# A change to a kernel

A Trainium2 kernel in raw Bass for eight cores. Each change is traced through the code before it is run; then its result is given, and at the end why.

## The inputs

From the reference program:

~~~python
D_MODEL = 1024
BATCH = 8
SEQ = 8192
DEPTH = 1
DEC_BATCH = 2
DEC_SEQ = 8192
PAST_LEN = 128
GRID_W = 64
N_HEADS = 8
HEAD_DIM = 64
D_ATTN = N_HEADS * HEAD_DIM
D_CONV = 512
CONV_W = 3
WIN_ROWS_MAX = 8
WIN_COLS = 16
COL_BLOCK = 16
KEY_COL_BLOCK = COL_BLOCK + WIN_COLS
N_COL_BLOCKS = GRID_W // COL_BLOCK
N_BRANCHES = 2
D_IN_PROJ = 3 * D_ATTN + 3 * D_CONV + N_BRANCHES * D_MODEL
D_FF = ((8 * D_MODEL + 3 * 256 - 1) // (3 * 256)) * 256
RMS_EPS = 1e-6
NEG_INF = -1e30
kernel_name = "hybrid_natten_shortconv_encoder"
def setup_inputs(seed: int = 0) -> dict:
    key = jax.random.key(seed)
    ks = jax.random.split(key, 16)
    f32 = jnp.float32
    n = lambda k, shape, s: jax.random.normal(k, shape, f32) * s
    return {
        "x_prompt": n(ks[0], (BATCH, SEQ, D_MODEL), 1.0),
        "x_sample": n(ks[1], (DEC_BATCH, DEC_SEQ, D_MODEL), 1.0),
        "norm_mix_g": 1.0 + n(ks[2], (DEPTH, D_MODEL), 0.02),
        "w_in": n(ks[3], (DEPTH, D_MODEL, D_IN_PROJ), D_MODEL ** -0.5),
        "b_gate": n(ks[4], (DEPTH, N_BRANCHES * D_MODEL), 0.02),
        "rpb": n(ks[5], (DEPTH, N_HEADS, 2 * WIN_ROWS_MAX - 1, 2 * WIN_COLS - 1), 0.5),
        "conv_w": n(ks[6], (DEPTH, CONV_W, D_CONV), CONV_W ** -0.5),
        "w_attn_branch": n(ks[7], (DEPTH, D_ATTN, D_MODEL), D_ATTN ** -0.5),
        "w_conv_branch": n(ks[8], (DEPTH, D_CONV, D_MODEL), D_CONV ** -0.5),
        "w_out": n(ks[9], (DEPTH, D_MODEL, D_MODEL), D_MODEL ** -0.5),
        "norm_ffn_g": 1.0 + n(ks[10], (DEPTH, D_MODEL), 0.02),
        "w_ffn_in": n(ks[11], (DEPTH, D_MODEL, 2 * D_FF), D_MODEL ** -0.5),
        "w_ffn_down": n(ks[12], (DEPTH, D_FF, D_MODEL), D_FF ** -0.5),
        "norm_final_g": 1.0 + n(ks[13], (D_MODEL,), 0.02),
    }
~~~

## The kernel

This version passes the check below. Parts that the changes do not touch are left out, as marked.

~~~python
import math
import numpy as np
from contextlib import ExitStack
import concourse.bass as bass
import concourse.mybir as mybir
from concourse.bass_utils import run_bass_kernel_spmd
F32 = mybir.dt.float32
BF16 = mybir.dt.bfloat16
AF = mybir.ActivationFunctionType
ALU = mybir.AluOpType
D = 1024
DA = 512
DC = 512
DFF = 2816
NH = 8
GW = 64
NCORES = 8
EPS = 1e-6
NEG = -30000.0
NSLOT = 5
class Res:
    __slots__ = ("name", "w", "r")
    def __init__(self, name):
        self.name = name
        self.w = None
        self.r = {}
class Op:
    __slots__ = ("eng", "fn", "deps", "key", "val", "need", "dma")
class Sched:
    ENGS = ("sp", "pe", "act", "dve", "pool")
    def __init__(self):
        self.q = {e: [] for e in self.ENGS}
        self.dma_cnt = {}
    def op(self, eng, fn, R=(), W=(), dma=None):
        o = Op()
        o.eng, o.fn, o.dma = eng, fn, dma
        o.need = dma is not None
        o.key = dma if dma is not None else eng
        o.val = 0
        if dma is not None:
            self.dma_cnt[dma] = self.dma_cnt.get(dma, 0) + 1
            o.val = 16 * self.dma_cnt[dma]
        deps = {}
        def add(d, raw):
            if d is None or d is o:
                return
            if d.dma is None and o.dma is None and d.eng == eng:
                if eng == "pe" or not raw:
                    return
            deps[id(d)] = d
        for r in R:
            add(r.w, True)
        for r in W:
            add(r.w, False)
            for x in r.r.values():
                add(x, False)
        o.deps = list(deps.values())
        for d in o.deps:
            d.need = True
        for r in R:
            r.r[eng if dma is None else ("d", id(o))] = o
        for r in W:
            r.w = o
            r.r = {}
        self.q[eng].append(o)
        return o
    def barrier_op(self, eng, deps):
        o = Op()
        o.eng, o.fn, o.dma, o.need, o.key, o.val = eng, None, None, False, eng, 0
        o.deps = list(deps)
        for d in o.deps:
            d.need = True
        self.q[eng].append(o)
        return o
    def finalize(self):
        for e in self.ENGS:
            c = 0
            for o in self.q[e]:
                if o.dma is None and o.need and o.fn is not None:
                    c += 1
                    o.val = c
    def emit(self, eng, handle, sems):
        waited = {}
        for o in self.q[eng]:
            for d in o.deps:
                if waited.get(d.key, 0) < d.val:
                    handle.wait_ge(sems[d.key], d.val)
                    waited[d.key] = d.val
            if o.fn is None:
                continue
            ins = o.fn(handle)
            if o.need:
                ins.then_inc(sems[o.key], 16 if o.dma is not None else 1)
def chunk_masks(NB, RS, total_rows):
    RC = NB * 8
    out = {}
    for b in range(1, NB + 1):
        for i in range(4):
            for o in range(-3, 4):
                some = np.zeros((2, 2), bool)
                every = np.ones((2, 2), bool)
                for core in range(NCORES):
                    r0 = core * RC + 8 * (b - 1) + 2 * i
                    for qr in range(2):
                        r = (r0 + qr) % RS
                        seq = (r0 + qr) // RS
                        rs = min(max(r - 4, 0), RS - 8)
                        for kr in range(2):
                            kx = r0 + 2 * o + kr
                            ok = 0 <= kx < total_rows and kx // RS == seq and rs <= kx % RS < rs + 8
                            some[qr, kr] |= ok
                            every[qr, kr] &= ok
                out[b, i, o] = (some, every)
    return out
def bias_columns(masks):
    out = {}
    for (b, i, o), (some, every) in masks.items():
        if some.any() and not every.all():
            for qr in range(2):
                if some[qr].any() or some[0].any():
                    out[b, i, o, qr] = len(out)
    return out
def slots_of(i):
    ol = [-2, -1, 0, 1, 2]
    if i == 0:
        ol = ol + [3]
    if i == 3:
        ol = [-3] + ol
    return sorted(ol)
def build_program(NB, RS, total_rows):
    nc = bass.Bass("TRN2", target_bir_lowering=False)
    NBT = NB + 2
    S = Sched()
    masks = chunk_masks(NB, RS, total_rows)
    bcol = bias_columns(masks)
    def din(name, shape, dt=F32):
        return nc.dram_tensor(name, list(shape), dt, kind="ExternalInput").ap()
# ... lines 138 to 154 left out
    y_d = nc.dram_tensor("y", [NB * 512, D], F32, kind="ExternalOutput").ap()
    s_win = nc.dram_tensor("s_win", [10, 128, 8, 512], BF16).ap()
    s_wbr = nc.dram_tensor("s_wbr", [2, 128, 8, 512], BF16).ap()
    s_wout = nc.dram_tensor("s_wout", [2, 128, 8, 512], BF16).ap()
    s_wfi = nc.dram_tensor("s_wfi", [11, 128, 8, 2, 256], BF16).ap()
    s_wfd = nc.dram_tensor("s_wfd", [2, 128, 22, 512], BF16).ap()
    s_x1 = nc.dram_tensor("s_x1", [4, 128, D], F32).ap()
    es = ExitStack()
    with es:
        def sb(name, shape, dt):
            return es.enter_context(nc.sbuf_tensor("sb_" + name, list(shape), dt))
# ... lines 166 to 196 left out
        NXN = 4
        xntm = [sb(f"xntm{i}", [128, D], BF16) for i in range(NXN)]
        xntmR = [Res(f"xntm{i}") for i in range(NXN)]
        xw = sb("xw", [128, 4, D], F32)
        xwR = [Res(f"xw{i}") for i in range(4)]
        qT = sb("qT", [128, 4, 2, 512], BF16)
        qTR = Res("qT")
        NTMP = 4
# ... lines 205 to 224 left out
        NST = 8
# ... lines 226 to 229 left out
        ps = es.enter_context(nc.psum_tensor("ps", [128, 4096], F32))
        bankR = [Res(f"bank{i}") for i in range(8)]
        def bank(k):
            return ps[:, k * 512:(k + 1) * 512]
        def bank_bf(k):
            return ps[:, k * 512:(k + 1) * 512].bitcast(BF16)
        SB0, PV0 = 4, 6
        cnt = {"mm": 0, "tp": 0, "st": 0, "tmp": 0, "xn": 0, "pe": 0, "at": 0}
        def turn(what, n):
            k = cnt[what] % n
            cnt[what] += 1
            return k
        def next_mm():
            return turn("mm", 4)
        def cload(dst, src, key, res):
            S.op("sp", lambda e, d=dst, s=src: e.dma_start(out=d, in_=s), W=[res], dma=key)
        def const_loads():
            for n, (dst, src) in enumerate(((rbias, rb_d), (bg16, bg16_d), (cw, cw_d), (cm, cm_d), (cvt, cv_d))):
                cload(dst[:, :], src, f"c{n}", partR[n])
            cload(gffn[:, :], gffn_d, "c5", gainR["ffn"])
            cload(gfin[:, :], gfin_d, "c6", gainR["fin"])
        partR = [Res(f"part{n}") for n in range(5)]
        def memsets():
            S.op("dve", lambda e: e.memset(negh[:, :], -0.5), W=[neghR])
            S.op("dve", lambda e: e.memset(pH[:, :], 0.0), W=[pHR])
            for i in range(3):
                S.op("dve", lambda e, i=i: e.memset(vv[i][:, :, :, 64:65], 1.0), W=vR[i])
            S.op("dve", lambda e: e.memset(qT[:, :, :, :], 0.0), W=[qTR])
        def const_work():
            cm3 = cm[:, :].rearrange("p (b t) -> p b t", t=2)
            for c in range(4):
                S.op("dve", lambda e, c=c: e.tensor_scalar(out=w0m[:, c, :], in0=cm3[:, :, 0], scalar1=cw[:, c * 3:c * 3 + 1],
                                                            scalar2=None, op0=ALU.mult), R=partR, W=[constR])
                S.op("dve", lambda e, c=c: e.tensor_scalar(out=w2m[:, c, :], in0=cm3[:, :, 1], scalar1=cw[:, c * 3 + 2:c * 3 + 3],
                                                            scalar2=None, op0=ALU.mult), R=partR, W=[constR])
            S.op("dve", lambda e: e.tensor_scalar(out=bg16[:, :], in0=bg16[:, :], scalar1=0.5, scalar2=None, op0=ALU.mult),
                 R=partR, W=[constR])
        wgR = {}
        def cast(gk, dst, src):
            if gk not in wgR:
                wgR[gk] = Res("wg")
            S.op("pool", lambda e: e.dma_start(out=dst, in_=src), W=[wgR[gk]], dma="wg_" + "_".join(str(x) for x in gk))
        def kp(ap):
            return ap.rearrange("(k p) w -> p k w", p=128)
        def cast_group(gk):
# ... lines 275 to 277 left out
            elif gk[0] == "win":
                g = gk[1]
                dst = s_win[g].rearrange("p k (u w) -> p k u w", u=2)
                for u in range(2):
                    c0 = 3072 + u * 1024 + (g - 6) * 256
                    cast(gk, dst[:, :, u, :], kp(w_in_d[:, c0:c0 + 256]))
            elif gk[0] == "wbr":
                for u, wd in ((0, w_ab_d), (1, w_cb_d)):
# ... lines 286 to 288 left out
            elif gk[0] == "wfi":
                for u in range(2):
                    c0 = u * DFF + gk[1] * 256
                    cast(gk, s_wfi[gk[1]][:, :, u, :], kp(w_fi_d[:, c0:c0 + 256]))
            else:
                k0, k1 = KC0[gk[1]][gk[3]], KC0[gk[1]][gk[3] + 1]
                cast(gk, s_wfd[gk[2]][:, k0:k1, :], kp(w_fd_d[k0 * 128:k1 * 128, gk[2] * 512:(gk[2] + 1) * 512]))
        er5 = er[:, :, :].rearrange("p o (h r q) -> p o h r q", h=NH, r=2)
        def er_stage(h):
            if h < 2:
                return mx[:, 4 * h:4 * h + 4, :], [r for c in range(4 * h, 4 * h + 4) for r in mxR[c]]
            if h < 5:
                return zT[h - 2][:, :, :], [zTR[h - 2]]
            return ((aT[:, :, :], aTR), (cT[:, :, :], cTR), (hT[:, 8:12, :], hTR[8:12]))[h - 5]
        def er_head(h):
            buf, res = er_stage(h)
            eg = buf.rearrange("p a b -> p (a b)").bitcast(F32)[:, 0:960].rearrange("p (d q) -> p d q", d=15)
            def load():
                S.op("sp", lambda e: e.dma_start(out=eg, in_=rpbx_d[:, h, :, :]), W=res, dma=f"egh{h}")
            def work():
                S.op("act", lambda e: e.activation(out=eg, in_=eg, func=AF.Exp), R=res, W=res)
                for qr in range(2):
                    for kr in range(2):
                        d0 = 1 + kr - qr
                        p0, p1 = kr * 64, kr * 64 + 64
                        S.op("dve", lambda e, qr=qr, p0=p0, p1=p1, d0=d0: e.tensor_tensor(
                            out=er5[p0:p1, :, h, qr, :], in0=eg[p0:p1, d0:d0 + 13:2, :],
                            in1=cvt[p0:p1, :].unsqueeze(1).to_broadcast([64, 7, 64]), op=ALU.mult),
                            R=res + [partR[4]], W=[erR])
# ... lines 318 to 320 left out
        KVW = [("win", 1), ("win", 2), ("win", 3), ("win", 5)]
        def w_ffn():
            out = []
            for ph in range(2):
                out += [("wfi", ph * NG0 + gi) for gi in range((NG0, NG1)[ph])]
                out += [("wfd", ph, n, s) for n in range(2) for s in range(2)]
            return out
        def w_mixer(b):
            out = [("win", 4), ("wbr", 0), ("win", 6), ("win", 7), ("wbr", 1), ("win", 8), ("win", 9)]
            if 1 < b < NB:
                out += [("win", 0)]
            out += [("wout", 0), ("wout", 1)]
            if 1 < b < NB:
                out += KVW
            return out
        wseq = [("win", 1), ("win", 2), ("win", 0), ("win", 3), ("win", 5)] + [("win", 0)] + KVW + w_mixer(1)
        for b in range(2, NB + 1):
            wseq = wseq + w_mixer(b) + w_ffn()
        wseq = wseq + w_ffn()
        first_use = list(dict.fromkeys(wseq))
        def group_src(gk):
            if gk[0] == "win":
                return s_win[gk[1]].rearrange("p k w -> p (k w)")
            if gk[0] == "wbr":
                return s_wbr[gk[1]].rearrange("p k w -> p (k w)")
            if gk[0] == "wout":
                return s_wout[gk[1]].rearrange("p k w -> p (k w)")
            if gk[0] == "wfi":
                return s_wfi[gk[1]].rearrange("p k u w -> p (k u w)")
            k0, k1 = KC0[gk[1]][gk[3]], KC0[gk[1]][gk[3] + 1]
            return s_wfd[gk[2]][:, k0:k1, :].rearrange("p k w -> p (k w)")
        wstate = {"use": 0, "load": 0, "cast": 0, "cap": 1}
        def cast_upto(n):
            while wstate["cast"] < min(n, len(first_use)):
                cast_group(first_use[wstate["cast"]])
                wstate["cast"] += 1
        def casts_at(u):
            early = (4, 5, 6, 8, 8, 11, 11, 12, 12, 13)
            return early[u] if u < len(early) else 14 + (u - len(early)) * 3 // 4
        def wfill(upto):
            while wstate["load"] < min(upto, len(wseq), wstate["cap"]):
                li = wstate["load"]
                sl = li % NSLOT
                src = group_src(wseq[li])
                cast_upto(first_use.index(wseq[li]) + 1)
                S.op("sp", lambda e, sl=sl, src=src: e.dma_start(out=ring[sl][:, 0:src.shape[1]], in_=src),
                     R=[wgR[wseq[li]]], W=[ringR[sl]], dma=f"ring{sl}")
                wstate["load"] += 1
        def wnext(expect, keep=0):
            cast_upto(casts_at(wstate["use"]))
            u = wstate["use"]
            assert wseq[u] == expect, (wseq[u], expect)
            wfill(u - keep + NSLOT)
            wstate["use"] += 1
            return ring[u % NSLOT], ringR[u % NSLOT]
        waiting = []
        def later(n, fn):
            waiting.append([n, fn])
        def tick():
            due = [w for w in waiting if w[0] <= 1]
            waiting[:] = [[w[0] - 1, w[1]] for w in waiting if w[0] > 1]
            for _, fn in due:
                fn()
        def mm_group(out_ap, bankres, pairs, start=True, stop=True):
            n = len(pairs)
            for k, (l, r, rs) in enumerate(pairs):
                S.op("pe", lambda e, l=l, r=r, k=k: e.matmul(out_ap, l, r, start=(start and k == 0), stop=(stop and k == n - 1),
                                                             skip_group_check=not (start and stop)),
                     R=rs, W=[bankres])
        casting = {"on": True}
        def side_engine():
            return "dve" if casting["on"] else "pool"
        def rstd_of(src_ap, srcR, junk_ap, junkR):
            k = turn("st", NST)
            S.op("act", lambda e: e.activation(out=junk_ap, in_=src_ap, func=AF.Square, accum_out=st[:, k, 0:1]),
                 R=[srcR], W=[junkR, stR[k]])
            S.op("pool", lambda e: e.tensor_scalar(out=st[:, k, 1:2], in0=st[:, k, 0:1], scalar1=1.0 / D, scalar2=EPS,
                                                   op0=ALU.mult, op1=ALU.add), R=[stR[k]], W=[stR[k]])
            S.op("pool", lambda e: e.tensor_tensor(out=st[:, k, 2:3], in0=st[:, k, 1:2], in1=negh[:, 0:1], op=ALU.pow),
                 R=[stR[k], neghR], W=[stR[k]])
            return k
        def norm_tile(src_ap, srcR, gain, gR, lag=2):
            xi = turn("xn", NXN)
            k = rstd_of(src_ap, srcR, xntm[xi][:, :], xntmR[xi])
            def scale():
                S.op("dve", lambda e: e.scalar_tensor_tensor(out=xntm[xi][:, :], in0=src_ap, scalar=st[:, k, 2:3],
                                                             in1=gain[:, :], op0=ALU.mult, op1=ALU.mult),
                     R=[srcR, stR[k], gR], W=[xntmR[xi]])
            if lag:
                later(lag, scale)
            else:
                scale()
            return xi
        def transpose_to(src_tm, srcR, nchunk, dst_ap, dstRs):
            tb = SB0 + turn("tp", 2)
            pb = bank_bf(tb)
            for c in range(nchunk):
                S.op("pe", lambda e, c=c: e.transpose(pb[:, c * 128:(c + 1) * 128], src_tm[:, c * 128:(c + 1) * 128],
                                                      ident[:, :]), R=[srcR, identR], W=[bankR[tb]])
            src3 = pb[:, 0:nchunk * 128].rearrange("p (c t) -> p c t", c=nchunk)
            S.op("dve", lambda e: e.tensor_copy(out=dst_ap, in_=src3), R=[bankR[tb]], W=dstRs)
        xn_of = {}
        def xb(b):
            return (hT, xnT0R) if b == 0 or (b == 3 and guest["on"]) else (xnT[b % 2], xnTR[b % 2])
        def move_in():
            S.op("sp", lambda e: e.dma_start(out=xnT[1][:, :, :], in_=hT[:, 0:8, :]), R=xnT0R, W=xnTR[1], dma="mv")
            guest["on"] = False
        guest = {"on": True}
        def at_of(b):
            return (hT[:, 8:12, :], aT2R) if b == 2 else (aT, aTR)
        aT2R = [Res(f"aT2_{i}") for i in range(4)]
        def pre_load(b, i):
            tok0 = (b * 4 + i) * 128
            q, key = ("sp", "xinh") if casting["on"] else ("pool", "xin")
            S.op(q, lambda e: e.dma_start(out=xin[:, :], in_=x_d[tok0:tok0 + 128, :]), W=[xinR], dma=key)
        def pre_norm(b, i, lag=2):
            xn_of[b, i] = norm_tile(xin[:, :], xinR, gmix, gainR["mix"], lag)
        def pre_tr(b, i):
            xi = xn_of[b, i]
            transpose_to(xntm[xi], xntmR[xi], 8, xb(b)[0][:, 0:8, i * 128:(i + 1) * 128], [xb(b)[1][i]])
        def proj(w3, wr, c, b, t0=0, t1=512):
            bk = next_mm()
            xt, xr = xb(b)
            xr = xr[t0 // 128:(t1 + 127) // 128]
            mm_group(bank(bk)[:, 0:t1 - t0], bankR[bk],
                     [(w3[:, kc, c * 128:(c + 1) * 128], xt[:, kc, t0:t1], [wr] + xr) for kc in range(8)])
            return bk
        def w8(t):
            return t[:, :].rearrange("p (k w) -> p k w", k=8)
        def span_of(b):
            if b == 0:
                return (256, 512), (448, 512)
            if b == NBT - 1:
                return (0, 256), (0, 64)
            return (0, 512), (0, 512)
        def kv_units(blocks):
            ws = {}
            units = []
            def k_unit(b, hc, first):
                ks = b % 3
                t0, t1 = span_of(b)[0]
                if first:
                    ws["k"] = wnext(("win", 1))
                wt, wr = ws["k"]
                bk = proj(w8(wt), wr, hc, b, t0, t1)
                S.op("act", lambda e: e.activation(out=kT[ks][:, hc, t0:t1], in_=bank(bk)[:, 0:t1 - t0], func=AF.Copy),
                     R=[bankR[bk]], W=[kTR[ks]])
            def v_unit(b, i, first):
                ks = b % 3
                xt, xr = xb(b)
                if first:
                    ws["v"] = wnext(("win", 2))
                wt, wr = ws["v"]
                w3 = w8(wt)
                bk = next_mm()
                mm_group(bank(bk), bankR[bk], [(xt[:, kc, i * 128:(i + 1) * 128], w3[:, kc, :], [wr, xr[i]])
                                               for kc in range(8)])
                S.op("dve", lambda e: e.tensor_copy(out=vv[ks][:, i, :, 0:64], in_=bank(bk).rearrange("p (h d) -> p h d", h=NH)),
                     R=[bankR[bk]], W=[vR[ks][i]])
            for b in blocks:
                t0, t1 = span_of(b)[0]
                for hc in range(4):
                    units.append((8 * (t1 - t0) / 512, lambda b=b, hc=hc: k_unit(b, hc, b == blocks[0] and hc == 0)))
            for b in blocks:
                t0, t1 = span_of(b)[0]
                for i in range(t0 // 128, t1 // 128):
                    units.append((8, lambda b=b, i=i, f=(b == blocks[0] and i == t0 // 128): v_unit(b, i, f)))
            return units
        def z_units(blocks):
            ws = {}
            units = []
            def u_unit(b, c, first):
                z0, z1 = span_of(b)[1]
                if first:
                    ws["u"] = wnext(("win", 3))
                    ws["c"] = wnext(("win", 5), keep=1)
                us = turn("tmp", NTMP)
                ws["us"] = us
                bk = proj(w8(ws["u"][0]), ws["u"][1], c, b, z0, z1)
                S.op("act", lambda e: e.activation(out=tmp[us][:, 0:z1 - z0], in_=bank(bk)[:, 0:z1 - z0], func=AF.Copy),
                     R=[bankR[bk]], W=[tmpR[us]])
            def c_unit(b, c):
                ks = b % 3
                z0, z1 = span_of(b)[1]
                us = ws["us"]
                bk = proj(w8(ws["c"][0]), ws["c"][1], c, b, z0, z1)
                S.op("dve", lambda e: e.tensor_tensor(out=zT[ks][:, c, z0:z1], in0=bank(bk)[:, 0:z1 - z0],
                                                      in1=tmp[us][:, 0:z1 - z0], op=ALU.mult),
                     R=[bankR[bk], tmpR[us]], W=[zTR[ks]])
            for c in range(4):
                for b in blocks:
                    w = 8 * (span_of(b)[1][1] - span_of(b)[1][0]) / 512
                    units.append((w, lambda b=b, c=c: u_unit(b, c, b == blocks[0] and c == 0)))
                    units.append((w, lambda b=b, c=c: c_unit(b, c)))
            return units
        def q_units(b):
            ws = {}
            def unit(hc):
                if hc == 0:
                    ws["q"] = wnext(("win", 0))
                bk = proj(w8(ws["q"][0]), ws["q"][1], hc, b)
                for hh in range(2):
                    S.op("act", lambda e, hh=hh: e.activation(
                        out=qT[hh * 64:hh * 64 + 64, hc, hh, :], in_=bank(bk)[hh * 64:hh * 64 + 64, :], func=AF.Copy, scale=0.125),
                        R=[bankR[bk]], W=[qTR])
            return [(8, lambda hc=hc: unit(hc)) for hc in range(4)]
        def conv_parts(b, c):
            ks = b % 3
            zp, zn = (b - 1) % 3, (b + 1) % 3
            def one():
                S.op("dve", lambda e: e.tensor_scalar(out=cvo[:, :], in0=zT[ks][:, c, :],
                                                      scalar1=cw[:, c * 3 + 1:c * 3 + 2], scalar2=None, op0=ALU.mult),
                     R=[zTR[ks], constR, cvoR], W=[cvoR])
                S.op("dve", lambda e: e.scalar_tensor_tensor(out=cvo[:, 1:512], in0=zT[ks][:, c, 0:511],
                                                             scalar=cw[:, c * 3:c * 3 + 1], in1=cvo[:, 1:512],
                                                             op0=ALU.mult, op1=ALU.add),
                     R=[zTR[ks], constR, cvoR], W=[cvoR])
            def two():
                S.op("dve", lambda e: e.scalar_tensor_tensor(out=cvo[:, 0:1], in0=zT[zp][:, c, 511:512],
                                                             scalar=w0m[:, c, b:b + 1], in1=cvo[:, 0:1],
                                                             op0=ALU.mult, op1=ALU.add),
                     R=[zTR[zp], constR, cvoR], W=[cvoR])
                S.op("dve", lambda e: e.scalar_tensor_tensor(out=cvo[:, 511:512], in0=zT[zn][:, c, 0:1],
                                                             scalar=w2m[:, c, b:b + 1], in1=cvo[:, 511:512],
                                                             op0=ALU.mult, op1=ALU.add),
                     R=[zTR[zn], constR, cvoR], W=[cvoR])
            def three():
                S.op("dve", lambda e: e.scalar_tensor_tensor(out=cT[:, c, 0:511], in0=zT[ks][:, c, 1:512],
                                                             scalar=cw[:, c * 3 + 2:c * 3 + 3], in1=cvo[:, 0:511],
                                                             op0=ALU.mult, op1=ALU.add),
                     R=[zTR[ks], constR, cvoR], W=[cTR[c]])
                S.op("dve", lambda e: e.tensor_copy(out=cT[:, c, 511:512], in_=cvo[:, 511:512]), R=[cvoR], W=[cTR[c], cvoR])
            return [one, two, three]
        def bg_units(b):
            ws = {}
            def unit(c):
                if c == 0:
                    ws["g"] = wnext(("win", 4))
                bk = proj(w8(ws["g"][0]), ws["g"][1], c, b)
                S.op("dve", lambda e: e.tensor_tensor(out=cT[:, c, :], in0=bank(bk), in1=cT[:, c, :], op=ALU.mult),
                     R=[bankR[bk], cTR[c]], W=[cTR[c]])
            return [(8, lambda c=c: unit(c)) for c in range(4)]
        def attn_chunks(b, tiles=range(4)):
            sides = []
            for i in tiles:
# ... lines 566 to 570 left out
                for m, (s_, o, some, every) in enumerate(olist):
                    sides.append(attn_side(b, i, s_, o, some, every, m == 0, m == len(olist) - 1))
                    if m == 0 and i > 0:
                        sides.append(attn_tr(b, i - 1))
            return sides + ([(lambda: None, None), attn_tr(b, 3)] if 3 in tiles else [])
        def attn_side(b, i, s_, o, some, every, first, last):
            g2 = 4 * b + i + o
# ... lines 578 to 580 left out
            def pre():
                rows = [0, 1] if some[0].any() else [1]
                q0 = i * 128 + (0 if 0 in rows else 64)
                nq = 64 * len(rows)
                for hc in range(4):
                    bk = SB0 + hc // 2
                    oap = bank(bk).rearrange("p (a g q) -> p a g q", a=2, g=2)[:, hc % 2, :, 128 - nq:128]
                    S.op("pe", lambda e, hc=hc, oap=oap: e.matmul(
                        oap, kT[k2][:, hc, i2 * 128:(i2 + 1) * 128], qT[:, hc, :, q0:q0 + nq], start=(hc % 2 == 0), stop=True,
                        skip_group_check=True),
                        R=[kTR[k2], qTR], W=[bankR[bk]])
                sbk = [bankR[SB0], bankR[SB0 + 1]]
                ps8 = ps[:, SB0 * 512:SB0 * 512 + 1024]
                pb = turn("pe", 2)
                ph = 64 if half else 128
                if len(rows) == 2 and every.all():
                    S.op("act", lambda e: e.activation(out=pexp[pb][:, :], in_=ps8, func=AF.Exp), R=sbk, W=[pexpR[pb]])
                else:
                    pe4 = pexp[pb][:, :].rearrange("p (h r q) -> p h r q", h=NH, r=2)
                    ps4 = ps8.rearrange("p (h r q) -> p h r q", h=NH, r=2)
                    for qr in rows:
                        col = bcol[b, i, o, qr]
                        S.op("act", lambda e, qr=qr, col=col: e.activation(
                            out=pe4[0:ph, :, qr, :], in_=ps4[0:ph, :, qr, :], func=AF.Exp, bias=rbias[0:ph, col:col + 1]),
                            R=sbk + [constR], W=[pexpR[pb]])
                if half:
                    v4 = [t.rearrange("p (h r q) -> p h r q", h=NH, r=2)[0:64, :, 1, :]
                          for t in (pH[:, :], pexp[pb][:, :], er[:, o + 3, :])]
                    S.op("dve", lambda e: e.tensor_tensor(out=v4[0], in0=v4[1], in1=v4[2], op=ALU.mult),
                         R=[pexpR[pb], erR], W=[pHR])
                    held["p"] = (pH, pHR)
                else:
                    S.op("dve", lambda e: e.tensor_tensor(out=pT[pb][:, :], in0=pexp[pb][:, :], in1=er[:, o + 3, :], op=ALU.mult),
                         R=[pexpR[pb], erR], W=[pTR[pb]])
                    held["p"] = (pT[pb], pTR[pb])
            def post():
                p, pR = held["p"]
                for h in range(NH):
                    bk = PV0 + h // 4
                    oap = bank(bk)[:, (h % 4) * 65:(h % 4) * 65 + 65]
                    S.op("pe", lambda e, oap=oap, h=h: e.matmul(
                        oap, p[:, h * 128:(h + 1) * 128], vv[k2][:, i2, h, :], start=(first and h % 4 == 0), stop=last,
                        skip_group_check=True),
                        R=[pR, vR[k2][i2]], W=[bankR[bk]])
                if last:
# ... lines 626 to 629 left out
                    S.op("dve", lambda e: e.reciprocal(out=rden[ri][:, :].rearrange("p (b h) -> p b h", b=2), in_=pv4[:, :, :, 64]),
                         R=pvR, W=[rdenR[ri]])
                    for hb in range(2):
                        S.op("dve", lambda e, hb=hb: e.tensor_tensor(
                            out=atm[ri][:, hb * 256:(hb + 1) * 256].rearrange("p (h d) -> p h d", h=4),
                            in0=pv4[:, hb, :, 0:64],
                            in1=rden[ri][:, hb * 4:(hb + 1) * 4].unsqueeze(2).to_broadcast([128, 4, 64]), op=ALU.mult),
                            R=pvR + [rdenR[ri]], W=[atmR[ri]])
            return pre, post
        def attn_tr(b, i):
            def pre():
                at, atR = at_of(b)
                transpose_to(atm[i % 2], atmR[i % 2], 4, at[:, :, i * 128:(i + 1) * 128], [atR[i]])
            return pre, None
        def merge_units(b):
            xs = b % 2
            ws = {}
            units = []
            def g_unit(c, u):
                kq, j = c // 2, c % 2
                if u == 0 and c % 4 == 0:
                    ws["br"] = wnext(("wbr", c // 4))
                if u == 0 and j == 0:
                    ws["g"] = wnext(("win", 6 + kq), keep=1 + kq % 2)
                wt, wr = ws["g"]
                wg = wt[:, :].rearrange("p (k u j w) -> p k j u w", k=8, j=2, u=2)
                gs = turn("tmp", NTMP)
                ws["t", u] = gs
                bk = next_mm()
                mm_group(bank(bk), bankR[bk], [(wg[:, kc, j, u, :], xnT[xs][:, kc, :], [wr] + xnTR[xs]) for kc in range(8)])
                S.op("act", lambda e: e.activation(out=tmp[gs][:, :], in_=bank(bk), func=AF.Tanh, scale=0.5,
                                                   bias=bg16[:, 8 * u + c:8 * u + c + 1]),
                     R=[bankR[bk], constR], W=[tmpR[gs]])
            def b_unit(c, u):
                wt, wr = ws["br"]
                w3 = w8(wt)
                cc = c % 4
                gs = ws["t", u]
                bk = next_mm()
                if u == 0:
                    at, atR = at_of(b)
                    prs = [(w3[:, kc, cc * 128:(cc + 1) * 128], at[:, kc, :], [wr] + atR) for kc in range(4)]
                else:
                    prs = [(w3[:, 4 + kc, cc * 128:(cc + 1) * 128], cT[:, kc, :], [wr, cTR[kc]]) for kc in range(4)]
                mm_group(bank(bk), bankR[bk], prs)
                S.op("dve", lambda e: e.scalar_tensor_tensor(out=tmp[gs][:, :], in0=tmp[gs][:, :], scalar=1.0, in1=bank(bk),
                                                             op0=ALU.add, op1=ALU.mult),
                     R=[bankR[bk], tmpR[gs]], W=[tmpR[gs]])
                if u == 1:
                    ga, gc = ws["t", 0], ws["t", 1]
                    S.op(side_engine(), lambda e: e.tensor_tensor(out=mx[:, c, :], in0=tmp[ga][:, :], in1=tmp[gc][:, :], op=ALU.add),
                         R=[tmpR[ga], tmpR[gc]], W=mxR[c])
            for c in range(8):
                for u in range(2):
                    units.append((8, lambda c=c, u=u: g_unit(c, u)))
                for u in range(2):
                    units.append((4, lambda c=c, u=u: b_unit(c, u)))
            return units
        def load_xw(b, i):
            tok0 = (b * 4 + i) * 128
            q, key = ("sp", f"xwh{i}") if b < 3 else ("pool", f"xw{i}")
            later(0 if b < 3 else 5, lambda: S.op(q, lambda e: e.dma_start(out=xw[:, i, :], in_=x_d[tok0:tok0 + 128, :]),
                                                  W=[xwR[i]], dma=key))
        x1R = [Res(f"x1_{i}") for i in range(4)]
        def spill(i):
            S.op("sp", lambda e: e.dma_start(out=s_x1[i], in_=xw[:, i, :]), R=[xwR[i]], W=[x1R[i]], dma=f"x1s{i}")
        def main_rows():
            return [(xw[:, i, :], xwR[i], f"xw{i}") for i in range(4)]
        def main_mx():
            return mx, mxR
        last_mx = xnT[(NB + 1) % 2]
        last_mxR = [xnTR[(NB + 1) % 2] for c in range(8)]
        last_rows = [(t[:, :, :].rearrange("p a b -> p (a b)").bitcast(F32), r, f"x1{n}")
                     for n, (t, r) in enumerate(list(zip(kT, kTR)) + [(zT[0], zTR[0])])]
        def unspill():
            for i in range(4):
                ap, res, key = last_rows[i]
                S.op("pool", lambda e, i=i, ap=ap: e.dma_start(out=ap, in_=s_x1[i]), R=[x1R[i]], W=[res], dma=key)
        def norm_spilled(i):
            ap, res, _ = last_rows[i]
            xn_of["f", 1, i] = norm_tile(ap, res, gffn, gainR["ffn"])
        def wout_units(b):
            ws = {}
            units = []
            def unit(i, n):
                if i == 0 and n == 0:
                    a = wnext(("wout", 0))
                    ws["o"] = (a, wnext(("wout", 1), keep=1))
                wt, wr = ws["o"][n]
                w3 = w8(wt)
                bk = next_mm()
                mm_group(bank(bk), bankR[bk], [(mx[:, kc, i * 128:(i + 1) * 128], w3[:, kc, :], [wr, mxR[kc][i]])
                                               for kc in range(8)])
                S.op("dve", lambda e: e.scalar_tensor_tensor(out=xw[:, i, n * 512:(n + 1) * 512], in0=bank(bk), scalar=0.5,
                                                             in1=xw[:, i, n * 512:(n + 1) * 512], op0=ALU.mult, op1=ALU.add),
                     R=[bankR[bk], xwR[i]], W=[xwR[i]])
                if n == 1 and b > 1:
                    xn_of["f", b, i] = norm_tile(xw[:, i, :], xwR[i], gffn, gainR["ffn"], 5 if b == 2 else 2)
            for i in range(4):
                for n in range(2):
                    units.append((8, lambda i=i, n=n: unit(i, n)))
            return units
        def norm2_tr(b, i):
            def pre():
                xi = xn_of["f", b, i]
                fx, fxR = (last_mx, last_mxR) if b == 1 else main_mx()
                transpose_to(xntm[xi], xntmR[xi], 8, fx[:, :, i * 128:(i + 1) * 128], [fxR[c][i] for c in range(8)])
            return pre, None
        final_stores = []
        def ffn_units(b, mxs=main_mx(), rows=main_rows()):
            fx, fxR = mxs
            ws = {}
            units = []
            def in_unit(ph, gi, jj, u):
                if jj == 0 and u == 0:
                    ws["fi"] = wnext(("wfi", ph * NG0 + gi))
                wt, wr = ws["fi"]
                w5 = wt[:, :].rearrange("p (k u j w) -> p k j u w", k=8, j=2, u=2)
                jl = gi * 2 + jj
                bk = next_mm()
                mm_group(bank(bk), bankR[bk], [(w5[:, kc, jj, u, :], fx[:, kc, :], [wr] + fxR[kc]) for kc in range(8)])
                if u == 0:
                    ss = turn("tmp", NTMP)
                    ws["s"] = ss
                    S.op("act", lambda e: e.activation(out=tmp[ss][:, :], in_=bank(bk), func=AF.Tanh, scale=0.5),
                         R=[bankR[bk]], W=[tmpR[ss]])
                    S.op("dve", lambda e: e.scalar_tensor_tensor(out=tmp[ss][:, :], in0=tmp[ss][:, :], scalar=1.0, in1=bank(bk),
                                                                 op0=ALU.add, op1=ALU.mult),
                         R=[bankR[bk], tmpR[ss]], W=[tmpR[ss]])
                else:
                    ss = ws["s"]
                    S.op("dve", lambda e: e.tensor_tensor(out=hT[:, jl, :], in0=bank(bk), in1=tmp[ss][:, :], op=ALU.mult),
                         R=[bankR[bk], tmpR[ss]], W=[hTR[jl]])
            def dn_unit(ph, n, s, i):
                if i == 0:
                    ws["fd"] = wnext(("wfd", ph, n, s))
                    if s == 0:
                        ws["bk"] = [next_mm() for _ in range(4)]
                k0, k1 = KC0[ph][s], KC0[ph][s + 1]
                wt, wr = ws["fd"]
                w3 = wt[:, 0:(k1 - k0) * 512].rearrange("p (k w) -> p k w", w=512)
                bk = ws["bk"][i]
                base = KC0[ph][0]
                mm_group(bank(bk), bankR[bk], [(hT[:, kc - base, i * 128:(i + 1) * 128], w3[:, kc - k0, :], [wr, hTR[kc - base]])
                                               for kc in range(k0, k1)], start=(s == 0), stop=(s == 1))
                if s == 0:
                    return
                row, rowR, key = rows[i]
                S.op("dve", lambda e: e.scalar_tensor_tensor(out=row[:, n * 512:(n + 1) * 512], in0=bank(bk), scalar=0.5,
                                                             in1=row[:, n * 512:(n + 1) * 512], op0=ALU.mult, op1=ALU.add),
                     R=[bankR[bk], rowR], W=[rowR])
                if ph == 1 and n == 1:
                    xi = turn("tmp", NTMP)
                    k = rstd_of(row, rowR, tmp[xi][:, :].bitcast(BF16), tmpR[xi])
                    def scale():
                        S.op("dve", lambda e: e.scalar_tensor_tensor(out=row, in0=row, scalar=st[:, k, 2:3],
                                                                     in1=gfin[:, :], op0=ALU.mult, op1=ALU.mult),
                             R=[rowR, stR[k], gainR["fin"]], W=[rowR])
                        tok0 = ((b - 1) * 4 + i) * 128
                        final_stores.append(S.op("pool", lambda e: e.dma_start(out=y_d[tok0:tok0 + 128, :], in_=row),
                                                 R=[rowR], dma=key))
                        if 1 < b < NB:
                            load_xw(b + 1, i)
                    later(2, scale)
            for ph in range(2):
                for gi in range((NG0, NG1)[ph]):
                    for jj in range(2):
                        for u in range(2):
                            units.append((8, lambda ph=ph, gi=gi, jj=jj, u=u: in_unit(ph, gi, jj, u)))
                for n in range(2):
                    for s in range(2):
                        for i in range(4):
                            units.append((KC0[ph][s + 1] - KC0[ph][s], lambda ph=ph, n=n, s=s, i=i: dn_unit(ph, n, s, i)))
            return units
        def weave(units, sides, lead=0.0, until=1.0, extras=()):
            total = float(sum(w for w, _ in units))
            span = (until - lead) * total
            at = [lead * total + span * k / max(1, len(sides)) for k in range(len(sides))]
            extras = sorted(extras, key=lambda x: x[0])
            done, ns, nx, post = 0.0, 0, 0, None
            for w, f in units + [(0, None)]:
                last = f is None
                while nx < len(extras) and (last or extras[nx][0] * total <= done):
                    extras[nx][1]()
                    nx += 1
                while ns < len(sides) and (last or at[ns] <= done + 1e-9):
                    if post is not None:
                        post()
                    pre, post = sides[ns]
                    pre()
                    ns += 1
                if not last:
                    f()
                    tick()
                    done += w
            if post is not None:
                post()
        def conv_extras(b):
            parts = [p for c in range(4) for p in conv_parts(b, c)]
            return [(0.05 + 0.9 * k / len(parts), p) for k, p in enumerate(parts)]
        def conv_behind_z(b):
            return [(0.25 * (c + 1) + 0.07 * k + 0.01, p) for c in range(4) for k, p in enumerate(conv_parts(b, c))]
        def pre_tiles(b):
            return () if b >= NBT else (0, 1) if b == NBT - 1 else (0, 1, 2, 3)
        def pre_extras(b):
            out = []
            for i in pre_tiles(b):
                out.append((0.02 + 0.22 * i, lambda i=i: pre_load(b, i)))
                out.append((0.14 + 0.22 * i, lambda i=i: pre_norm(b, i, 5 if casting["on"] else 2)))
            return out
        def pre_slow(b, i0):
            return [(0.02 + 0.5 * k + 0.24 * n, lambda k=k, f=f: f(b, i0 + k))
                    for k in range(2) for n, f in enumerate((pre_load, lambda b, i: pre_norm(b, i, 6)))]
# ... lines 843 to 847 left out
        def early_load(n):
            ap, res, key = stage[n % len(stage)]
            tok0 = (early[n][0] * 4 + early[n][1]) * 128
            S.op("sp", lambda e: e.dma_start(out=ap, in_=x_d[tok0:tok0 + 128, :]), W=[res], dma=key)
        def early_square(n):
            ap, res, _ = stage[n % len(stage)]
            xi = turn("xn", NXN)
            xn_of[early[n]] = xi
            scales[n] = (xi, rstd_of(ap, res, xntm[xi][:, :], xntmR[xi]), ap, res)
        def early_scale(n):
            xi, k, ap, res = scales[n]
            S.op("dve", lambda e: e.scalar_tensor_tensor(out=xntm[xi][:, :], in0=ap, scalar=st[:, k, 2:3], in1=gmix[:, :],
                                                         op0=ALU.mult, op1=ALU.mult),
                 R=[res, stR[k], gainR["mix"]], W=[xntmR[xi]])
# ... lines 862 to 891 left out
        def trs(b):
            return [((lambda i=i: pre_tr(b, i)), None) for i in pre_tiles(b)]
# ... lines 894 to 901 left out
        for b in range(2, NB + 1):
            nt = b + 2
            if b < NB:
                weave(bg_units(b) + merge_units(b), [], extras=pre_slow(4, 2) if b == 2 else ())
                weave(q_units(b + 1) + wout_units(b), trs(nt))
                weave(kv_units((nt,)) + z_units((nt,)), [norm2_tr(b, i) for i in range(4)], lead=0.35 if b == 2 else 0.25)
                weave(ffn_units(b), attn_chunks(b + 1), extras=conv_extras(b + 1) + pre_extras(nt + 1))
                casting["on"] = False
            else:
                unspill()
                weave(bg_units(b) + merge_units(b), [], extras=[(0.4 + 0.15 * i, lambda i=i: norm_spilled(i)) for i in range(4)])
# ... lines 913 to 917 left out
        assert wstate["use"] == len(wseq)
        S.barrier_op("sp", final_stores[-8:])
        S.finalize()
        keys = set()
# ... lines 922 to 924 left out
        sems = {k: es.enter_context(nc.semaphore(f"s_{k}")) for k in sorted(keys)}
        block = es.enter_context(nc.Block())
        @block.sync
        def _(eng):
            S.emit("sp", eng, sems)
        @block.tensor
        def _(eng):
            S.emit("pe", eng, sems)
        @block.scalar
        def _(eng):
            S.emit("act", eng, sems)
        @block.vector
        def _(eng):
            S.emit("dve", eng, sems)
        @block.gpsimd
        def _(eng):
            S.emit("pool", eng, sems)
    return nc
def host_consts(core, NB, RS, total_rows):
    RC = NB * 8
# ... lines 945 to 963 left out
def run_layer(xall, RS, w, NB):
    import ml_dtypes
    total_rows = xall.shape[0] // GW
    RC = NB * 8
# ... lines 968 to 1011 left out
def kernel(x_prompt, x_sample, norm_mix_g, w_in, b_gate, rpb, conv_w, w_attn_branch, w_conv_branch, w_out,
# ... lines 1013 to 1016 left out
    RS = seq // GW
    xall = np.concatenate([xp.reshape(-1, D), xs.reshape(-1, D)], axis=0)
    total_rows = xall.shape[0] // GW
    NB = total_rows // NCORES // 8
# ... lines 1021 to 1027 left out
~~~

## The check

Each version is built for the chip and then run in the instruction-level simulator with its race detector on. The run must end, and the outputs must be finite and agree with the reference within bounds. A version can fail by a data race, a semaphore race, a deadlock, NaN or inf, wrong values, a read of memory that it has not written, or a refusal by the build. The simulator fills memory that was never written with NaN and refuses most reads of bytes that still belong to an earlier tile. The race detector takes semaphore waits and drains, with what follows from them, as order. Queue order serves between TensorE's matmuls and transposes, except in the row-tile case below; on another engine it does not order a compute instruction's write after an earlier compute instruction's read, whatever the distance. It also counts as data races, when nothing orders them, two engines on one PSUM bank and 32-partition quadrant, reads included; two matmuls from different row tiles of one tiling mode into one bank and quadrant; and two Pool instructions in which different Q7 cores both read or both write the same 16 partitions, the cores being counted from each operand's start partition. A wait on an engine's compute instruction covers its earlier compute instructions. Most reads of SBUF or PSUM bytes last written under another tensor's name are refused, padding included.

## Change 1, to the kernel above

~~~diff
--- before.py
+++ after.py
@@ -1,4 +1,3 @@
-import math
 import numpy as np
 from contextlib import ExitStack
 import concourse.bass as bass
@@ -6,6 +5,7 @@
 from concourse.bass_utils import run_bass_kernel_spmd
 F32 = mybir.dt.float32
 BF16 = mybir.dt.bfloat16
+I32 = mybir.dt.int32
 AF = mybir.ActivationFunctionType
 ALU = mybir.AluOpType
 D = 1024
@@ -18,6 +18,7 @@
 EPS = 1e-6
 NEG = -30000.0
 NSLOT = 5
+ND = 3
 class Res:
     __slots__ = ("name", "w", "r")
     def __init__(self, name):
@@ -419,6 +420,8 @@
                                                       ident[:, :]), R=[srcR, identR], W=[bankR[tb]])
             src3 = pb[:, 0:nchunk * 128].rearrange("p (c t) -> p c t", c=nchunk)
             S.op("dve", lambda e: e.tensor_copy(out=dst_ap, in_=src3), R=[bankR[tb]], W=dstRs)
+        def dma_transpose_to(src_tm, srcR, dst_ap, dstRs):
+            S.op("sp", lambda e: e.dma_start_transpose(out=dst_ap, in_=src_tm[:, :]), R=[srcR], W=dstRs, dma="xt")
         xn_of = {}
         def xb(b):
             return (hT, xnT0R) if b == 0 or (b == 3 and guest["on"]) else (xnT[b % 2], xnTR[b % 2])
@@ -437,7 +440,11 @@
             xn_of[b, i] = norm_tile(xin[:, :], xinR, gmix, gainR["mix"], lag)
         def pre_tr(b, i):
             xi = xn_of[b, i]
-            transpose_to(xntm[xi], xntmR[xi], 8, xb(b)[0][:, 0:8, i * 128:(i + 1) * 128], [xb(b)[1][i]])
+            dst, dstRs = xb(b)[0][:, 0:8, i * 128:(i + 1) * 128], [xb(b)[1][i]]
+            if b < 4:
+                transpose_to(xntm[xi], xntmR[xi], 8, dst, dstRs)
+            else:
+                dma_transpose_to(xntm[xi], xntmR[xi], dst, dstRs)
         def proj(w3, wr, c, b, t0=0, t1=512):
             bk = next_mm()
             xt, xr = xb(b)
@@ -733,7 +740,7 @@
             def pre():
                 xi = xn_of["f", b, i]
                 fx, fxR = (last_mx, last_mxR) if b == 1 else main_mx()
-                transpose_to(xntm[xi], xntmR[xi], 8, fx[:, :, i * 128:(i + 1) * 128], [fxR[c][i] for c in range(8)])
+                dma_transpose_to(xntm[xi], xntmR[xi], fx[:, :, i * 128:(i + 1) * 128], [fxR[c][i] for c in range(8)])
             return pre, None
         final_stores = []
         def ffn_units(b, mxs=main_mx(), rows=main_rows()):
~~~

### Trace

1. The diff, hunk by hunk.
 - `import math` goes.
 - `I32` and `ND = 3` are added. No printed line uses either.
 - `dma_transpose_to` is added: one SP DMA from `xntm[xi]` ([128,1024] bf16) into a [128,8,128] bf16 view, with key `"xt"`.
 - `pre_tr(b, i)` keeps the PE path for b < 4. For b >= 4 it issues the DMA into `xb(b)[0]`, resource `xb(b)[1][i]`.
 - `norm2_tr` always uses the DMA, into `mx`, or into `last_mx` when b is 1. Its resources are `fxR[c][i]` for eight c. Banks 4 and 5 lose these transposes.

2. Names. Does anything printed still need `math`? No printed line calls it. The left-out part of run_layer is unseen, and the verdict does not rest on it. `I32` and `ND` are inert.

3. Legality of the operands. The source is SBUF bf16 with 128 partitions, a multiple of 16. The destination is SBUF with 128-element bf16 runs, and i*128 elements is i*256 bytes. The step from c to c+1 is 512 elements along the same partition, so no later dimension steps a partition. The queue is SP. The Trainium skill's DMA page asks for HWDGE, a 2-byte dtype, an SBUF destination and 32-byte alignment. Offsets inside the tensors meet this. How the 8 chunks fold into the middle dimension is the builder's rule: the PE path gives dst[p,c,t] = src[t,c*128+p], and the [1024,128] transpose cut into 8 blocks of 128 gives the same. Nothing printed contradicts it.

4. Two transpose streams? Both new callers go through `S.op("sp", ...)`, and no other queue transposes by DMA. That leaves one stream, so the cross-stream corruption does not arise.

5. Does the source arrive written? `pre_tr(4, i)` reads `xntmR[xi]`, whose last writer is the DVE `scale` op. `add(r.w, True)` keeps that dependency, since the new op is a DMA. Before overwriting, the destination waits for its PE readers through `r.r.values()`. PE consumers later read `xr` or `fxR[kc]` and depend on the transposes. The edges exist.

6. Deadlock? Each dependency names an op recorded earlier, and each queue is emitted in recorded order. SP stalls behind a transpose waiting on DVE only until earlier-recorded work finishes. No cycle.

7. The semaphore counts. `self.dma_cnt[dma] = ... + 1` and `o.val = 16 * self.dma_cnt[dma]` give every transpose a value on the single semaphore `s_xt`. The question is whether transpose n+1 can be in flight while some engine waits for 16n.
 The first uses: at b = 2, nt = 4, the line `weave(q_units(b + 1) + wout_units(b), trs(nt))` runs. NB is 1280 rows / 8 / 8 = 20, so b < NB and `pre_tiles(4)` gives four tiles. The values are: pre_tr(4,0) 16, pre_tr(4,1) 32, pre_tr(4,2) 48, pre_tr(4,3) 64.

8. Positions. The units are 4 of weight 8 (q) and 8 of weight 8 (wout), total 96. There are four sides with lead 0, so `at` = 0, 24, 48, 72. pre_tr(4,0) is recorded before the first q unit and pre_tr(4,1) after three units. What does pre_tr(4,1) wait on? R is its own `xntm` slot, written by its DVE scale. W is `xnTR[0][1]`, with readers in PE work for block 2. The resource written by pre_tr(4,0) is `xnTR[0][0]`, a different one, and its source is a different `xntm` slot. So no dependency joins transpose 1 to transpose 2.
 The SP ops between them are ring loads: they wait on `ringR[sl]` readers and `wgR`, not on `xt`. SP can therefore issue the second while the first is still moving.

9. Who waits for 16? `norm_tile` takes `turn("xn", NXN)` with NXN = 4. With the block-4 tiles as the last four turns, the next turn belongs to `wout_units(2)`, unit i=0, n=1, sixth in the list (done = 40 when it is recorded). It reuses the slot of tile (4,0). There `rstd_of(..., xntm[xi][:, :], xntmR[xi])` makes ACT write junk squares into the slot that pre_tr(4,0) reads. The W loop adds that DMA reader, so `emit` writes `wait_ge(s_xt, 16)` on ACT. By then pre_tr(4,1), value 32, is already in the SP queue with no edge to that wait. Its increments are unordered with the wait.

10. What the hardware does with it. The Trainium skill's DMA page says that participating engines finish independently, each posting +1, and that with two DMAs in flight on one semaphore a wait for a lower multiple can pass on the later one's early completions. It also says completion is not FIFO per issuing engine. So increments of a later transpose can stand in for those of the one that a wait counts, and ACT may overwrite `xntm` bytes still being read. Such a wait can be met by different increments.

11. Does this depend on the exact slot rotation? No. In `norm2_tr(2, i)`, the four transposes write `mxR[c][0..3]` from four slots and again have no mutual edge. The first FFN `in_unit` has `fxR[kc]` in R, four resources with increasing values, so PE waits for the smallest first while the others may be in flight.

12. Do the older shared keys have the same pattern? `ring{sl}` reloads wait for readers of the slot, which waited on the earlier load. `xinh` has W=[xinR], so each load waits on the last. `cast` chains through `wgR[gk]`. `c{n}`, `egh{h}` and `x1s{i}` are separate. Each keeps one transfer in flight per semaphore. `"xt"` has no such chain.

13. Weighing. Layout and legality leave a small doubt at the build. The data consequence, an early overwrite of `xntm`, follows only from the ambiguous wait. The unordered increments on `s_xt` exist on every schedule, starting at block 4's transposes. The forecast is a semaphore race.

Verdict before the run: it fails with a semaphore race (chance of passing: 6 in 100).

### Result

The version failed with a semaphore race.

~~~text
SemaphoreRace: Activation (I-32291) waits for semaphore $176 s_xt >= 32, which can be met by SP (I-240) (incremented it to 32) and also by SP (I-246) (incremented it to 64): on hardware the wait may pass after either.
~~~

## Trying a fix

Steps 9 and 10 found this fault. The message shows it at Activation's s_xt >= 32: I-240 is the 32 transpose, I-246 the 64 one, on a key shared by independent xntm slots. Each slot needs its own semaphore, so the helper is the place.

~~~diff
--- before.py
+++ after.py
@@ -422,5 +422,5 @@
             S.op("dve", lambda e: e.tensor_copy(out=dst_ap, in_=src3), R=[bankR[tb]], W=dstRs)
         def dma_transpose_to(src_tm, srcR, dst_ap, dstRs):
-            S.op("sp", lambda e: e.dma_start_transpose(out=dst_ap, in_=src_tm[:, :]), R=[srcR], W=dstRs, dma="xt")
+            S.op("sp", lambda e: e.dma_start_transpose(out=dst_ap, in_=src_tm[:, :]), R=[srcR], W=dstRs, dma="xt_" + srcR.name)
         xn_of = {}
         def xb(b):
~~~

A slot's next transpose waits for its DVE scale, which waits for the ACT square, which waits for the slot's previous transpose. Later increments therefore follow those that any earlier wait counted, on PE too. Three semaphores are added; s_xt was number 176 of 256, so space is likely. The remaining risk is the DMA transpose's chunk layout, whose values the race may have hidden. Chance of passing: 87 in 100.

The patched version passed the check.

The run confirms that one key per `xntm` slot passes the check with the transposes still on SP; no chip run was made. The patch cures the fault and adds no order: transposes from different slots may still overlap. The value risk in the forecast did not appear in the simulator. Printed keys show no other place to mend. Both callers go through the changed line.

## Why change 1 failed

The deciding rule is the message's, and the Trainium skill's DMA page agrees: two transfers in flight on one semaphore can fill each other's count, so, unless the waiting engine is already ordered after the increments that the wait counts, a wait is sound only where later increments follow the wait or the increments that it counted. On a chip the same exposure exists: ACT could overwrite bytes still being read, or PE could read unlanded ones.

The passing kernel transposed on PE with no DMA semaphore.

The trace in hindsight. Steps 7 to 10 decided it: one key, values 16 to 64, no edge between transposes, and an ACT wait from reuse of an `xntm` slot.

Step 9 picked the wait for 16, at done = 40. The message names the wait for 32, which the same rotation puts at done = 56. The slot reuse behind it is the same. That rotation assumed block 4's tiles were the last four turns, and the norms of (4,0) and (4,1) are not printed. Step 11 made the case independent of it.

The layout doubt in step 3 is settled for the simulator by the pass of the patched version, which keeps the same transposes. It is not settled for the chip.

To carry over. When a change moves work onto DMAs that share one semaphore key, take each wait on that key. Unless the waiting engine is already ordered after the increments that the wait counts, every increment that the wait does not count must be ordered after the wait, or after the increments that it counts. Where transfers have no such order and a wait counts only some of them, give them separate keys or add the order.
